# A change to a kernel

A Trainium2 kernel in raw Bass. Each change is traced through the code before it is run; then its result is given, and at the end why.

## The inputs

From the reference program:

~~~python
D_MODEL = 1024
BATCH = 1
SEQ = 256
DEPTH = 2
CTX_LEN = 256
GRID_W = 64
W_FOURIER = D_MODEL // 2
N_FOURIER_GROUPS = 4
W_SSM = D_MODEL // 2
SSM_GROUP = 16
N_SSM_GROUPS = W_SSM // SSM_GROUP
SSM_STATE = 64
DT_MIN = 1e-3
DT_MAX = 1e-1
D_FF = ((8 * D_MODEL // 3 + 255) // 256) * 256
N_EXPERTS = 8
TOP_K = 2
D_FF_EXPERT = 7 * D_MODEL // 2
N_DENSE = (DEPTH + 1) // 2
N_MOE = DEPTH // 2
OFF_SSM = W_FOURIER
OFF_GA = W_FOURIER + W_SSM
OFF_GB = OFF_GA + D_MODEL
IN_COLS = OFF_GB + D_MODEL
EPS = 1e-6
POS_BASE = 10000.0
kernel_name = 'fourier_s5_gated_moe_diffusion_block'
~~~

The reference program's inputs, by name, type and shape:

~~~text
x: float32 [1, 256, 1024]
c: float32 [1, 1024]
ctx: float32 [1, 256, 1024]
c_ctx: float32 [1024]
w_mod: float32 [2, 1024, 6144]
b_mod: float32 [2, 6144]
norm1_g: float32 [2, 1024]
norm2_g: float32 [2, 1024]
w_in: float32 [2, 1024, 3072]
w_four: float32 [2, 512, 1024]
ssm_a_re: float32 [2, 2, 32, 64]
ssm_a_im: float32 [2, 2, 32, 64]
ssm_log_dt: float32 [2, 2, 32]
ssm_b_re: float32 [2, 2, 32, 64, 16]
ssm_b_im: float32 [2, 2, 32, 64, 16]
ssm_c_re: float32 [2, 2, 32, 16, 64]
ssm_c_im: float32 [2, 2, 32, 16, 64]
ssm_d: float32 [2, 512]
w_glu_a: float32 [2, 512, 1024]
w_glu_b: float32 [2, 512, 1024]
w_out: float32 [2, 1024, 1024]
ffn_w_gate: float32 [1, 1024, 2816]
ffn_w_up: float32 [1, 1024, 2816]
ffn_w_down: float32 [1, 2816, 1024]
moe_w_router: float32 [1, 1024, 8]
moe_b_router: float32 [1, 8]
moe_w_gate: float32 [1, 8, 1024, 3584]
moe_w_up: float32 [1, 8, 1024, 3584]
moe_w_down: float32 [1, 8, 3584, 1024]
final_g: float32 [1024]
~~~

## The kernel

This version passes the check below. Parts that the changes do not touch are left out, as marked.

~~~python
from contextlib import ExitStack
import numpy as np
import concourse.bass as bass
from concourse import mybir
F32 = mybir.dt.float32
F32R = mybir.dt.float32r
I32 = mybir.dt.int32
U32 = mybir.dt.uint32
ALU = mybir.AluOpType
ACT = mybir.ActivationFunctionType
AX = mybir.AxisListType
P = 128
D = 1024
KD = D // P
CTX = 256
SEQ = 256
NT = CTX + SEQ
DEPTH = 2
WF = 512
MB = WF // P
CHUNK = 8
NCH = NT // CHUNK
ST = 64
SG = 16
# ... lines 25 to 33 left out
SLOT = 4096
NLAG = 2 * CHUNK - 1
GW = NLAG * SG
ADA_TILES = 12 * DEPTH
MOD_BATCH = (4, 8, 12, ADA_TILES)
FFN_MOD = 12
ITS = 2 * MB
# ... lines 41 to 72 left out
def program(nc, a, out, bps, cks, gds, uds, yds):
    top = ExitStack()
    with top:
        def sem(name):
            return top.enter_context(nc.semaphore(name))
        def sb(stack, name, shape, dt=F32):
            return stack.enter_context(nc.sbuf_tensor(name, shape, dt))
        ps = top.enter_context(nc.psum_tensor("ps", [P, 8, 512], F32))
        con = sb(top, "con", [P, C_N])
        hT = sb(top, "hT", [P, KD, NT])
# ... lines 83 to 100 left out
        raw_in = sem("raw_in")
        params_in = sem("params_in")
# ... lines 103 to 113 left out
        bw_stored = sem("bw_stored")
        c_made = sem("c_made")
        b_masked = sem("b_masked")
        cw_stored = [sem(f"cw_stored{i}") for i in range(2)]
        lags_done = sem("lags_done")
        g_made = sem("g_made")
        g_stored = sem("g_stored")
# ... lines 121 to 125 left out
        sq_ready = sem("sq_ready")
# ... lines 127 to 138 left out
        mix_ready = sem("mix_ready")
# ... lines 140 to 150 left out
        def side(keys):
            for n, key in enumerate(keys):
                b = 4 + n % 4
                bank_of[key] = (b, uses[b])
                uses[b] += 1
                if key[0] == "lag":
                    lag_at[key] = ITS * key[1] + 4 * key[2] + 3
                else:
                    side_order.append(key)
        def blocks_of(l, names):
            return [(n, l, m) for n in names for m in range(4 if n in ("u", "f") else 8)]
        dense([("ss", 0, 0)] + blocks_of(0, ("u", "ga", "f", "gb", "ya", "glub", "glua", "out")) + [("ss", 0, 1)], (0, 1))
        side([("turn", 0, n, r) for n in range(ITS) for r in range(2)])
        side([("lag", 0, mh) for mh in range(2)])
        side([("E", 0, m, d) for m in range(4) for d in range(2)])
        side([("dft1", 0, m, t) for m in range(4) for t in range(4)]
             + [("dft2", 0, m, s) for m in range(4) for s in range(2)])
        side([("Y", 0, mh, c) for mh in range(2) for c in range(2)])
        side([("turn", 1, n, r) for n in range(ITS) for r in range(2)])
        side([("lag", 1, mh) for mh in range(2)])
        ffn_keys = []
        for part, size in enumerate(PARTS):
# ... lines 173 to 184 left out
        def place(key):
            b, n = bank_of[key]
            if key in dense_at:
                return ps[:, b, :], dense_done, bank_free[b], dense_at[key], n
            if key in lag_at:
                return ps[:, b, :], lags_done, bank_free[b], lag_at[key], n
            return ps[:, b, :], side_done, bank_free[b], side_at[key], n
        def bank_for(pe, key):
            bank, _, free, _, n = place(key)
# ... lines 194 to 196 left out
        def arrived(eng, key):
            bank, done, free, i, _ = place(key)
            eng.wait_ge(done, i + 1)
            return bank, free
        def taken(eng, key):
            _, _, free, _, n = place(key)
            eng.wait_ge(free, n + 1)
        ffn_tiles = []
        for part, size in enumerate(PARTS):
            first = part * PARTS[0] // 2
            ffn_tiles += [("ffn_gu", 0, n) for n in range(first, first + size // 2)]
# ... lines 208 to 220 stand in the diff
        stream += [("w_glu_b", 1, 0), ("w_glu_a", 1, 0), ("w_out", 1, 0), ("w_out", 1, 1)]
        moves = stream
        stream = [k for k in stream if k[0] not in ("pack", "toep", "ys")]
        stream_at = {k: i for i, k in enumerate(stream)}
# ... lines 225 to 262 left out
        aT = sb(early, "aT", [P, KD, NT])
        ring = [sb(early, f"ring{i}", [P, SLOT]) for i in range(RING)]
        silu_c = sb(early, "silu_c", [P, KD, 2])
        mid = ExitStack()
        mix = ExitStack()
        zt = sb(mix, "zt", [P, CHUNK, 2, 32])
        lam1 = sb(mix, "lam1", [P, 2, 2 * 32])
# ... lines 270 to 275 stand in the diff
        pack = sb(mix, "pack", [P, MB, NT])
        GR = sb(mix, "GR", [P, 2 * SLOT])
        G2 = GR[:, 0:SLOT].rearrange("p (k t) -> p k t", k=KD)
# ... lines 279 to 284 left out
        zint = sb(par, "zint", [P, 2 * 32], I32)
        par.close()
# ... lines 287 to 294 stand in the diff
        CW0 = sb(work, "CW0", [P, 2, 4, (CHUNK + 1) * SG])
        LB0 = sb(work, "LB0", [P, 4, 2, 32])
        Gs = sb(work, "Gs", [P, 2, GW])
        work.close()
        stage = sb(mix, "stage", [P, MB, NT])
# ... lines 300 to 336 left out
        S = sb(moe, "S", [P, 2, P])
# ... lines 338 to 384 left out
        def _(sp):
            sp.dma_start(silu_c[:], a["cT"]).then_inc(cond_in, 16)
            sp.dma_start(con[:, :], a["con"]).then_inc(inputs_in, 16)
            def ring_load(key):
                n = stream_at[key]
                if n == RING:
                    for t, name in ((bmod, "bmod"), (gains, "gains"), (dskip, "dskip"), (wrt, "wrt"), (brt, "brt")):
                        sp.dma_start(t[:], a[name]).then_inc(inputs_in, 16)
# ... lines 393 to 403 stand in the diff
                        sp.wait_ge(mod_rows_done, before[2] + 1)
                    else:
                        _, done, _, at, _ = place(last_use[before])
                        sp.wait_ge(done, at + 1)
                src = tile_src(key)
                sp.dma_start(ring[n % RING][:, 0:src.shape[-1]], src).then_inc(landed[n % RING], 16)
            def pack_load(l):
                sp.wait_ge(u_stored, 16 * 4 * (l + 1))
# ... lines 412 to 415 left out
            def toep_load(l):
                sp.wait_ge(g_stored, 16 * 2 * (l + 1))
                for m in range(4):
                    _, done, _, at, _ = place(("dft2", l, m, 1))
                    sp.wait_ge(done, at + 1)
# ... lines 421 to 424 left out
            def ys_move(l, mh):
# ... lines 426 to 430 left out
                for j in range(CHUNK):
                    sp.dma_start(dv.rearrange("m (g p) (j c) -> j p (m g) c", p=SG, j=CHUNK)[j],
                                 yv[SG * j:SG * j + SG]).then_inc(y_stored[mh], 16)
                sp.wait_ge(y_stored[mh], 16 * CHUNK * (l + 1))
                sp.dma_start(pack[:, 2 * mh:2 * mh + 2, 0:CHUNK * n], dv.rearrange("m p c -> p m c")).then_inc(ys_in, 16)
# ... lines 436 to 448 left out
            def experts(pas):
                with sp.Fori(0, NE) as e:
                    x = e + NE * pas
                    for t in range(MRING, TILES + MRING):
                        sp.wait_ge(low_done, x * (2 * TILES) + 2 * (t - MRING) + 2)
# ... lines 454 to 457 left out
            sp.wait_ge(dense_done, dense_at[("out", DEPTH - 1, 7)] + 1)
# ... lines 459 to 461 left out
            sp.wait_ge(mlanded[MRING - 1], 16 * (NE * TILES // MRING + 1))
            sp.wait_ge(count_ready, 1)
            most = sp.value_load(cnti[0:1, 0:1], min_val=0, max_val=SEQ)
            with sp.If(most > P):
                experts(1)
                sp.wait_ge(mlanded[MRING - 1], 16 * (2 * NE * TILES // MRING + 1))
            sp.wait_ge(out_ready, 1)
            sp.dma_start(out, fin).then_inc(out_stored, 16)
            sp.wait_ge(out_stored, 16)
        @block.scalar
        def _(act):
            steps = [0]
            def link(ins):
                steps[0] += 1
                ins.then_inc(act_step, 1)
                act.wait_ge(act_step, steps[0])
            for t, n in ((zi, "lam"), (ldt, "ldt")):
                act.dma_start(t[:], a[n]).then_inc(table_in, 16)
            act.dma_start(hT[:], a["xT"]).then_inc(params_in, 16)
            act.dma_start(aT[:, :, 0:SEQ], a["pos"]).then_inc(params_in, 16)
            act.dma_start(raw[:].rearrange("p a r c h -> p (a r c h)"), a["bc"][0]).then_inc(raw_in, 16)
            act.wait_ge(cond_in, 16)
            nc.scalar.activation(silu_c[:], silu_c[:], ACT.Silu).then_inc(silu_c_ready, 1)
            def mod_rows(t):
                act.wait_ge(mod_rows_done, t + 1)
                if t >= 2:
# ... lines 488 to 494 stand in the diff
                    act.wait_ge(u_stored, 16 * 4)
# ... lines 496 to 504 stand in the diff
                                         scale=con[:, C_MC + c:C_MC + c + 1]).then_inc(b_masked, 1)
            def turned(l, n):
                mh, q = n // 4, n % 4
                if l == 1 and n:
                    act.wait_ge(bw_stored, 16 * n)
# ... lines 510 to 514 left out
                if l == 1:
                    for r in range(2):
                        taken(act, ("turn", l, n, r))
# ... lines 518 to 524 stand in the diff
                              CWs[b][:].rearrange("p r g c -> p (r g) c")[:, :, o:o + P]).then_inc(cw_stored[b], 16)
            def store_lags(l, mh):
                act.wait_ge(g_made, 2 * l + mh + 1)
                act.dma_start(gds[l, 2 * mh:2 * mh + 2].rearrange("m p c -> p m c"), Gs[:]).then_inc(g_stored, 16)
            def stage_u(l, m):
# ... lines 530 to 536 stand in the diff
                taken(act, key)
                act.dma_start(uds[l, m], stage[:, m, :]).then_inc(u_stored, 16)
            def stage_y(l, mh):
                n = NCH - HALF_C * l
                for c in range(2):
                    bank, free = arrived(act, ("Y", l, mh, c))
                    if mh == 0 and c == 0 and l == 0:
                        act.wait_ge(cw_stored[0], 16 * 4)
                        act.wait_ge(g_stored, 16 * 2)
# ... lines 546 to 561 left out
            def weights_high(i):
                if i >= len(ffn_tiles):
                    return
                if i >= 2:
                    _, done, _, at, _ = place(last_use[ffn_tiles[i - 2]])
                    act.wait_ge(done, at + 1)
                n_ = stream_at[ffn_tiles[i]]
                act.wait_ge(landed[n_ % RING], 16 * (n_ // RING + 1))
                w_ = tile_src(ffn_tiles[i]).shape[-1]
                nc.scalar.activation(FWH[i % 2][:, 0:w_], ring[n_ % RING][:, 0:w_], ACT.Copy).then_inc(w_high, 1)
# ... lines 572 to 574 left out
            def shift(l, n_):
                lo = CTX if (l, n_) == (1, 1) else 0
                split = (l, n_) == (0, 1)
                for kk in range(KD):
                    act.wait_ge(a_block, KD * (2 * l + n_) + kk + 1)
# ... lines 580 to 584 left out
            for l in range(DEPTH):
                t0 = CTX * l
# ... lines 587 to 596 left out
                if l == 0:
                    for k in range(4):
                        evac(("ga", l, k), G[:, k, t0:NT], ACT.Sigmoid, n)
                        turned(0, 2 * k)
                        turned(0, 2 * k + 1)
                        if k == 1:
                            mod_rows(5)
# ... lines 604 to 626 stand in the diff
                for m in range(4):
                    for s in range(l, 2):
                        evac(("dft2", l, m, s), uF[:, m, s * 256:s * 256 + 256], cols=256)
# ... lines 630 to 643 stand in the diff
                        store_reads(1, m)
                        if m in (5, 7):
# ... lines 646 to 653 stand in the diff
                root("ss", l, 1)
                shift(l, 1)
                if l == 0:
                    ahead = 2
                    for part, size in enumerate(PARTS):
                        m0 = part * PARTS[0]
                        for m in range(m0, m0 + size):
# ... lines 661 to 664 left out
                                hidden_high(m - 1, m0)
                            if m % 2:
# ... lines 667 to 679 stand in the diff
            nc.scalar.activation(wt[:, :, 1:2], wt[:, :, 0:1], ACT.Exp).then_inc(weights_exp, 1)
            for g in range(4):
# ... lines 682 to 691 left out
            def take_high(pas, e, what, dst):
                b, _, u = misc_use(pas, e, what)
                act.wait_ge(misc_done, u + 1)
                nc.scalar.activation(dst, ps[:, 6 + b, :], ACT.Copy).then_inc(misc_high, 1)
            def take_weights(pas, e, par):
                b, _, u = misc_use(pas, e, ("W", 0))
                act.wait_ge(misc_done, u + 1)
                nc.scalar.activation(SWT[:, par, :], ps[:, 6 + b, 0:SEQ], ACT.Copy).then_inc(misc_taken[b], 1)
# ... lines 700 to 741 left out
        def _(dve):
            V = nc.vector
            steps = [0]
            def link(ins):
                steps[0] += 1
                ins.then_inc(dve_step, 1)
                dve.wait_ge(dve_step, steps[0])
# ... lines 749 to 758 stand in the diff
            def exp_to(dst, x, n, r, w, ti, cols):
# ... lines 760 to 762 left out
                link(V.tensor_scalar(n[:, c], n[:, c], 1.4426950408889634, BIG, ALU.mult, ALU.add))
# ... lines 764 to 824 left out
            link(V.tensor_tensor(z[3], z[3], z[7], ALU.add))
            link(V.tensor_tensor(wv[:, 0, :], z[3], d1, ALU.mult))
            link(V.tensor_tensor(z[3], li, are, ALU.mult))
# ... lines 828 to 833 stand in the diff
                A_r, A_i = zt[:, k0 - 1:k1, 0, :], zt[:, k0 - 1:k1, 1, :]
# ... lines 835 to 843 left out
            def tables(l):
# ... lines 845 to 848 left out
                V.tensor_copy(L8[:, 0:2, :], zt[:, CHUNK - 1])
# ... lines 850 to 858 stand in the diff
                wr, wi = (wv[:, r, 32 * l:32 * l + 32].unsqueeze(2).to_broadcast([P, 32, SG]) for r in range(2))
                br, bi = raw[:, 0, 0], raw[:, 0, 1]
# ... lines 861 to 865 left out
                V.tensor_tensor(bi, x3, x4, ALU.add).then_inc(bbar_ready, 1)
# ... lines 867 to 885 left out
            def in_powers(l, n):
                d, b, back = n % 2, (n % 2 if l == 0 else 0), 2 - l
                c0 = 8 * (n // 2) + 4 * d
                if n >= back:
                    for r in range(2):
                        _, done, _, at, _ = place(("turn", l, n - back, r))
                        dve.wait_ge(done, at + 1)
                v = BPs[b][:].rearrange("p r g (j h) -> p r g j h", h=SG)
                j0 = 0 if d else CHUNK - 1
                for r in range(2):
                    V.tensor_copy(v[:, r, :, j0, :], raw[:, 0, r, c0:c0 + 4, :])
                js = slice(1, CHUNK) if d else slice(0, CHUNK - 1)
                ks = list(range(1, CHUNK)) if d else list(range(CHUNK - 1, 0, -1))
# ... lines 899 to 905 stand in the diff
                        dve.wait_ge(u_stored, 16 * 4)
# ... lines 907 to 915 stand in the diff
                V.tensor_scalar(v[:, 1, :, q0, :], raw[:, 1, 1, c0:c0 + 4, :], -1.0, None, ALU.mult)
                qs = slice(1, CHUNK + 1) if d else slice(0, CHUNK)
                ks = list(range(1, CHUNK + 1)) if d else list(range(CHUNK, 0, -1))
                spread(l, n, 1, [v[:, r, :, qs, :] for r in range(2)], ks).then_inc(c_made, 1)
                dve.wait_ge(c_made, ITS * l + n + 1)
            def lag_rows(l, mh):
                key = ("lag", l, mh)
                if 2 * l + mh:
                    dve.wait_ge(g_stored, 16 * (2 * l + mh))
                bank, free = arrived(dve, key)
                V.tensor_copy(Gs[:].rearrange("p m c -> p (m c)"), bank[:, 0:2 * GW]).then_inc(free, 1)
                taken(dve, key)
                o = SG * (CHUNK - 1)
                for m in range(2):
                    last = V.scalar_tensor_tensor(Gs[:, m, o:o + SG], con[:, C_E16:C_E16 + SG],
                                                  dskip[:, l, 2 * mh + m:2 * mh + m + 1], Gs[:, m, o:o + SG],
                                                  ALU.mult, ALU.add)
                last.then_inc(g_made, 1)
            def mod_columns(n_):
                lo, hi = (MOD_BATCH[n_ - 1] if n_ else 0), MOD_BATCH[n_]
                dve.wait_ge(mod_cols_done, hi)
                V.tensor_tensor(modf[:, 4 * lo:4 * hi, :],
                                ps[:, 3, 8 * lo:8 * hi].rearrange("p (a c) -> p a c", c=2),
                                bmodf[:, 4 * lo:4 * hi].unsqueeze(2).to_broadcast([P, 4 * (hi - lo), 2]),
                                ALU.add).then_inc(mod_cols_taken, 1)
                dve.wait_ge(mod_cols_taken, n_ + 1)
# ... lines 942 to 946 left out
            def square(m, lo):
                V.tensor_tensor(aT[:, m, lo:NT], hT[:, m, lo:NT], hT[:, m, lo:NT], ALU.mult).then_inc(sq_ready, 1)
            def norm(l, n_):
# ... lines 950 to 958 left out
                if (l, n_) == (0, 1):
                    for kk in range(KD):
                        dve.wait_ge(a_high, kk + 1)
                        for s_ in range(2):
                            v = slice(256 * s_, 256 * s_ + 256)
# ... lines 964 to 969 stand in the diff
                    dve.wait_ge(w_high, i + 1)
                    V.tensor_tensor(ringl[s_][:, 0:w_], ring[s_][:, 0:w_], FWH[i % 2][:, 0:w_].bitcast(F32),
                                    ALU.subtract).then_inc(w_low, 1)
# ... lines 973 to 987 left out
            for l in range(DEPTH):
                t0 = CTX * l
                n_ = NT - t0
# ... lines 991 to 994 left out
                if l == 0:
# ... lines 996 to 1013 stand in the diff
                UN = 8
                sb0 = scans[0]
                with dve.Fori(0, NCH // UN) as i:
                    for u in range(UN):
                        now = H[:, bass.ds(i * UN + u, 1), :, :].rearrange("p o r c -> p (o r) c")
# ... lines 1019 to 1024 left out
                        V.tensor_tensor(sc1[:], sc1[:], nxt, ALU.add).then_inc(scan_step, 1)
                        dve.wait_ge(scan_step, sb0 + i * (4 * UN) + 4 * u + 3)
                        V.tensor_tensor(nxt, sc1[:], sc2[:], ALU.add).then_inc(scan_step, 1)
                    dve.wait_ge(scan_step, sb0 + i * (4 * UN) + 4 * UN)
# ... lines 1029 to 1034 stand in the diff
                        in_powers(1, m)
                    taken(dve, ("ga", l, m))
                    bank, free = arrived(dve, ("ya", l, m))
                    V.tensor_tensor(G[:, m, t0:NT], G[:, m, t0:NT], bank[:, 0:n_], ALU.mult).then_inc(free, 1)
                if l == 0:
                    for k in range(ITS):
                        out_powers(1, k)
                        if k in (4, 7):
                            lag_rows(1, k // 5)
                for m in range(8):
                    taken(dve, ("glub", l, m))
                    taken(dve, ("gb", l, m))
# ... lines 1047 to 1058 stand in the diff
                norm(l, 1)
                if l == 0:
                    ahead = 2
# ... lines 1062 to 1095 left out
            V.tensor_tensor(sel[:], oh[:, :, 0, :], oh[:, :, 1, :], ALU.add).then_inc(sel_ready, 1)
# ... lines 1097 to 1126 left out
            def take_low(pas, e, what, x, high, low):
                b, _, u = misc_use(pas, e, what)
# ... lines 1129 to 1133 left out
            def scatter(pas, e, j):
                b, _, u = misc_use(pas, e, ("S", j))
# ... lines 1136 to 1145 left out
            def experts(pas):
# ... lines 1147 to 1183 left out
                b, n, _ = misc_use(pas, "after", ("S", 3))
# ... lines 1185 to 1189 left out
            V.tensor_tensor(fin, hT[:, :, CTX:NT], hT[:, :, CTX:NT], ALU.mult).then_inc(sq_ready, 1)
# ... lines 1191 to 1194 left out
            V.tensor_tensor(fin, fin,
                            gains[:, 4, :].unsqueeze(2).to_broadcast([P, KD, SEQ]), ALU.mult).then_inc(out_ready, 1)
        @block.tensor
        def _(pe):
            mm = nc.tensor.matmul
            def mod_sums(t):
                n = stream_at[("mod", 0, t)]
                pe.wait_ge(landed[n % RING], 16 * (n // RING + 1))
                if t:
                    pe.wait_ge(mod_rows_taken, t)
                wv = ring[n % RING][:].rearrange("p (k c) -> p k c", k=KD)
                for k in range(KD):
                    g = 32 * (k % 4)
                    last = mm(ps[g:g + 2, 2, :], silu_c[:, k, :], wv[:, k, :],
                              start=(k < 4), stop=(k >= 4), skip_group_check=True)
                last.then_inc(mod_rows_done, 1)
            def mod_turn(t):
                pe.wait_ge(mod_rows_taken, t + 1)
                if t in MOD_BATCH:
                    pe.wait_ge(mod_cols_taken, MOD_BATCH.index(t) + 1)
                for q in range(4):
                    last = mm(ps[:, 3, 8 * t + 2 * q:8 * t + 2 * q + 2], mrow[:, t % 2, P * q:P * q + P],
                              con[:, C_SEL:C_SEL + 2], start=True, stop=True)
                last.then_inc(mod_cols_done, 1)
            def turn(l, n):
                b = n % 2 if l == 0 else 0
                pe.wait_ge(powers_made, ITS * l + n + 1)
                for r in range(2):
                    bank = bank_for(pe, ("turn", l, n, r))
                    for g in range(4):
# ... lines 1225 to 1231 stand in the diff
                bank = bank_for(pe, ("lag", l, mh)) if q == 0 else place(("lag", l, mh))[0]
                o = GW * (q // 2) + (SG * (CHUNK - 1) if q % 2 else 0)
                s_ = 0 if q % 2 else SG
                for r in range(2):
                    for g in range(4):
                        rows = slice(32 * g, 32 * g + 32)
                        last = mm(bank[rows, o:o + P], LBs[b][:, g, r, :], CWs[b][:, r, g, s_:s_ + P],
                                  start=(q == 0 and r == 0), stop=(q == 3 and r == 1), skip_group_check=True)
                last.then_inc(lags_done, 1)
# ... lines 1241 to 1251 left out
            def slot(key):
                n = stream_at[key]
                pe.wait_ge(landed[n % RING], 16 * (n // RING + 1))
                return ring[n % RING]
            def product(key, pairs, cols=NT, blocks=None):
                bank = bank_for(pe, key)
                for k, (w, x) in enumerate(pairs):
                    if blocks:
                        pe.wait_ge(blocks[0], blocks[1] + k + 1)
                    last = mm(bank[:, 0:cols], w, x, start=(k == 0), stop=(k == len(pairs) - 1))
                last.then_inc(place(key)[1], 1)
            def split_product(key, wh, wl, xh, xl, n, blocks, tile):
# ... lines 1264 to 1275 left out
                last.then_inc(place(key)[1], 1)
            def sums(l, n):
                lo = CTX if (l, n) == (1, 1) else 0
                bank = bank_for(pe, ("ss", l, n))
                for k in range(KD):
                    pe.wait_ge(sq_ready, KD * (2 * l + n) + k + 1)
                    last = mm(bank[:, lo:NT], ones, aT[:, k, lo:NT], start=(k == 0), stop=(k == KD - 1))
                last.then_inc(dense_done, 1)
            for l in range(DEPTH):
                t0 = CTX * l
                n_ = NT - t0
                sums(l, 0)
                w = slot(("w_in", l, 1))[:].rearrange("p (k c) -> p k c", k=KD)
                for m in range(4):
                    product(("u", l, m), [(w[:, k, P * m:P * m + P], aT[:, k, :]) for k in range(KD)],
# ... lines 1291 to 1315 stand in the diff
                if l == 0:
                    for n in (ITS - 2, ITS - 1):
                        for r in range(2):
                            taken(pe, ("turn", 0, n, r))
                for m in range(4):
# ... lines 1321 to 1323 left out
                    for d in range(2):
                        bank = bank_for(pe, ("E", l, m, d))
                        for g in range(4):
                            for r in range(2):
                                o = (2 * g + r) * NCH
                                for c in range(2):
# ... lines 1330 to 1333 left out
                                        u_ = u_.rearrange("p (s c) -> p s c", s=2)[:, :, ::-1]
                                        o_ = o_.rearrange("p (s c) -> p s c", s=2)
# ... lines 1336 to 1344 stand in the diff
                        product(("dft1", l, m, t), [(uF[:, m, P * t:P * t + P], con[:, C_CS:C_CS + 256])], 256)
                for m in range(4):
                    for s in range(l, 2):
                        pairs = []
                        for k in range(2):
                            t = 2 * s + k
                            taken(pe, ("dft1", l, m, t))
                            pairs += [(Q[:, t, m, 0:P], con[:, C_CN + 256 * k:C_CN + 256 * k + 256]),
# ... lines 1353 to 1365 stand in the diff
                    if mh == 0:
                        pe.wait_ge(toep_in, 16 * CHUNK * (l + 1))
# ... lines 1368 to 1391 left out
                w = slot(("w_four", l, 0))[:].rearrange("p (k c) -> p k c", k=MB)
                for m in range(4):
                    taken(pe, ("dft2", l, m, 1))
                for m in range(8):
                    product(("ya", l, m), [(w[:, k, P * m:P * m + P], uF[:, k, t0:NT]) for k in range(MB)], n_)
# ... lines 1397 to 1425 stand in the diff
                if l == 0:
                    for i_, (name, _, t) in enumerate(ffn_tiles):
                        pe.wait_ge(w_high, i_ + 1)
                        part = int(name[-1]) if name[-1] in "01" else None
                        w_ = tile_src(ffn_tiles[i_]).shape[-1]
# ... lines 1431 to 1438 left out
                        else:
                            if t == 0:
                                pe.wait_ge(hid_low, sum(PARTS[:part + 1]))
                            wh, wl = (v.rearrange("p (k c) -> p k c", k=PARTS[part])
                                      for v in (FWH[i_ % 2][:, 0:w_], low))
                            for m in range(2):
# ... lines 1445 to 1454 stand in the diff
                              start=(k == 0), stop=(k == KD - 1))
            last.then_inc(logits_done, 1)
# ... lines 1457 to 1471 left out
            def misc(pas, e, what):
                b, n, _ = misc_use(pas, e, what)
# ... lines 1474 to 1502 left out
            def experts(pas):
# ... lines 1504 to 1508 left out
                for g in range(2):
                    b, n, _ = misc_use(pas, "before", ("G", g))
                    pe.wait_ge(misc_taken[b], n + 1)
                with pe.Fori(0, NE // 2) as i:
                    for par in range(2):
                        e = i * 2 + par
                        x = e + NE * pas
                        for t, (kind, c) in enumerate(moe_order):
                            buf = (par + t) % 2
                            high = x * (2 * TILES) + 2 * t
                            if kind == "down":
# ... lines 1520 to 1522 left out
                                b, n, _ = misc_use(pas, e, ("T", c))
                                pe.wait_ge(misc_taken[b], n + 1)
                            else:
# ... lines 1526 to 1529 left out
                                if kind == "gate" and c == 0 and par:
                                    for g in range(2):
                                        b, n, _ = misc_use(pas, e - 1, ("G", g))
# ... lines 1533 to 1569 left out
                    for g in range(2):
                        b, n, _ = misc_use(pas, e, ("G", g))
# ... lines 1572 to 1579 left out
            pe.wait_ge(sq_ready, 2 * DEPTH * KD + 1)
# ... lines 1581 to 1647 left out
~~~

## The check

Each version is built for the chip and then run in the instruction-level simulator with its race detector on. The run must end, and the outputs must be finite and agree with the reference within bounds. A version can fail by a data race, a semaphore race, a deadlock, NaN or inf, wrong values, a read of memory that it has not written, or a refusal by the build. The simulator fills memory that was never written with NaN and refuses most reads of bytes that still belong to an earlier tile.

## Change 1, to the kernel above

~~~diff
--- before.py
+++ after.py
@@ -208,13 +208,13 @@
             ffn_tiles += [("ffn_down" + str(part), 0, n) for n in range(4)]
         def mods(*ts):
             return [("mod", 0, t) for t in ts]
-        stream = mods(0, 1, 2, 3) + [("w_in", 0, 1)] + mods(4) + [("w_in", 0, 2), ("pack", 0, 0)] + mods(5)
-        stream += [("w_in", 0, 3)] + mods(6) + [("w_in", 0, 0)] + mods(7) + [("w_in", 0, 4), ("w_in", 0, 5)]
-        stream += [("toep", 0, 0), ("ck", 0, 0), ("ck", 0, 1), ("w_four", 0, 0)] + mods(8)
-        stream += [("ys", 0, 0), ("ys", 0, 1), ("w_glu_b", 0, 0)] + mods(9) + [("w_glu_a", 0, 0)] + mods(10)
-        stream += [("w_out", 0, 0)] + mods(11) + [("w_out", 0, 1)]
+        stream = mods(0, 1, 2, 3) + [("w_in", 0, 1)] + mods(4) + [("w_in", 0, 2)] + mods(5) + [("w_in", 0, 3), ("pack", 0, 0)]
+        stream += mods(6) + [("w_in", 0, 0)] + mods(7) + [("w_in", 0, 4)] + mods(8) + [("w_in", 0, 5)] + mods(9)
+        stream += [("ck", 0, 0), ("toep", 0, 0), ("ck", 0, 1), ("w_four", 0, 0)] + mods(10)
+        stream += [("ys", 0, 0), ("ys", 0, 1), ("w_glu_b", 0, 0)] + mods(11) + [("w_glu_a", 0, 0)]
+        stream += [("w_out", 0, 0), ("w_out", 0, 1)]
         for i, key in enumerate(ffn_tiles):
-            stream += [key] + (mods(FFN_MOD + i) if FFN_MOD + i < ADA_TILES else [])
+            stream += [key] + (mods(FFN_MOD + i - 1) if 0 < i <= ADA_TILES - FFN_MOD else [])
         stream += [("w_in", 1, 1), ("w_in", 1, 0), ("bp", 1, 0), ("pack", 1, 0), ("bp", 1, 1)]
         stream += [("w_in", 1, n) for n in (2, 3, 4, 5)]
         stream += [("toep", 1, 0), ("ck", 1, 0), ("ck", 1, 1), ("w_four", 1, 0), ("ys", 1, 0), ("ys", 1, 1)]
@@ -270,6 +270,10 @@
         wv = sb(mix, "wv", [P, 2, 2 * 32])
         raw = sb(mix, "raw", [P, 2, 2, 32, SG])
         tmp = sb(mix, "tmp", [P, 32 * SG])
+        work1 = ExitStack()
+        CW1 = sb(work1, "CW1", [P, 2, 4, (CHUNK + 1) * SG])
+        LB1 = sb(work1, "LB1", [P, 4, 2, 32])
+        work1.close()
         BP0 = sb(mix, "BP0", [P, 2, 4, P])
         BWs = sb(mix, "BWs", [P, 4, 2, P])
         G = sb(mix, "G", [P, KD, NT])
@@ -287,8 +291,6 @@
         uF = sb(mix, "uF", [P, MB, NT])
         prep = ExitStack()
         BP1 = sb(prep, "BP1", [P, 2, 4, P])
-        CW1 = sb(prep, "CW1", [P, 2, 4, (CHUNK + 1) * SG])
-        LB1 = sb(prep, "LB1", [P, 4, 2, 32])
         prep.close()
         H = sb(mix, "H", [P, NCH + 1, 2, 32])
         work = ExitStack()
@@ -393,11 +395,8 @@
                 if key[0] == "bp":
                     sp.wait_ge(bw_stored, 16 * 4 * (key[2] + 1))
                 if key[0] == "ck":
-                    if key[1] == 0:
-                        for b in range(2):
-                            sp.wait_ge(cw_stored[b], 16 * 2 * (key[2] + 1))
-                    else:
-                        sp.wait_ge(cw_stored[0], 16 * (4 + 4 * (key[2] + 1)))
+                    for b in range(2):
+                        sp.wait_ge(cw_stored[b], 16 * (4 * key[1] + 2 * (key[2] + 1)))
                 if n >= RING:
                     before = stream[n - RING]
                     if before[0] == "mod":
@@ -488,7 +487,7 @@
                     act.wait_ge(mod_cols_done, t - 1)
                 nc.scalar.activation(mrow[:, t % 2, :], ps[:, 2, :], ACT.Copy).then_inc(mod_rows_taken, 1)
             def masked(l, n):
-                b = n % 2 if l == 0 else 0
+                b = n % 2
                 c0 = 8 * (n // 2) + 4 * (n % 2)
                 act.wait_ge(bbar_ready, l + 1)
                 if l == 0 and n == 0:
@@ -496,9 +495,10 @@
                 if l == 1 and n == 0:
                     for mh in range(2):
                         act.wait_ge(y_stored[mh], 16 * CHUNK)
-                back = 2 - l
-                if n >= back:
-                    act.wait_ge(lags_done, ITS * l + n - back + 1)
+                if l == 1 and n == 1:
+                    act.wait_ge(bw_stored, 16 * ITS)
+                if n >= 2:
+                    act.wait_ge(lags_done, ITS * l + n - 1)
                 for c in range(2):
                     nc.scalar.activation(LBs[b][:].rearrange("p g r (c h) -> p c r g h", c=2)[:, c],
                                          raw[:, 0, :, c0:c0 + 4, :], ACT.Copy,
@@ -518,7 +518,7 @@
                     act.dma_start(bps[mh][:, D * q:D * q + D], BWs[:].rearrange("p g r c -> p (g r c)"))\
                         .then_inc(bw_stored, 16)
             def store_reads(l, n):
-                b = n % 2 if l == 0 else 0
+                b = n % 2
                 o = 0 if n % 2 == 0 else SG
                 act.wait_ge(c_made, ITS * l + n + 1)
                 act.dma_start(cks[2 * l + n // 4][:, D * (n % 4):D * (n % 4) + D].rearrange("p (a c) -> p a c", a=8),
@@ -530,7 +530,7 @@
                 key = ("u", l, m)
                 bank, free = arrived(act, key)
                 if l == 1 and m == 0:
-                    act.wait_ge(cw_stored[0], 16 * (4 + ITS))
+                    act.wait_ge(cw_stored[0], 16 * ITS)
                     act.wait_ge(g_stored, 16 * 4)
                 nc.scalar.activation(stage[:, m, :].rearrange("p (j c) -> p j c", j=CHUNK),
                                      bank.rearrange("p (c j) -> p j c", j=CHUNK), ACT.Copy).then_inc(free, 1)
@@ -604,23 +604,13 @@
                     masked(0, 0)
                     masked(0, 1)
                     for k in range(4, 8):
-                        i = 2 * (k - 4)
                         evac(("ga", l, k), G[:, k, t0:NT], ACT.Sigmoid, n)
-                        store_reads(0, i)
-                        store_reads(0, i + 1)
-                        if k == 7:
-                            store_lags(0, 0)
-                        if i + 2 < ITS:
-                            masked(0, i + 2)
-                            masked(0, i + 3)
-                    mod_rows(6)
-                    act.wait_ge(b_masked, 2 * ITS)
-                    act.dma_start(raw[:].rearrange("p a r c h -> p (a r c h)"), a["bc"][1]).then_inc(raw_in, 16)
+                        if k == 5:
+                            mod_rows(6)
                 for m in range(4):
                     evac(("f", l, m), uF[:, m, t0:NT], cols=n)
-                if l == 0:
-                    store_lags(0, 1)
-                    mod_rows(7)
+                    if l == 0 and m == 1:
+                        mod_rows(7)
                 for m in range(4):
                     for t in range(2 * l, 4):
                         evac(("dft1", l, m, t), Q[:, t, m, :], cols=2 * P)
@@ -630,14 +620,30 @@
                 if l == 1:
                     for m in range(8):
                         evac(("ga", l, m), G[:, m, t0:NT], ACT.Sigmoid, n)
+                if l == 0:
+                    mod_rows(8)
                 for m in range(8):
                     evac(("gb", l, m), G2[:, m, t0:NT], ACT.Sigmoid, n)
+                    if l == 0 and m < 4:
+                        for i in range(2 * m, 2 * m + 2):
+                            store_reads(0, i)
+                        if m == 3:
+                            store_lags(0, 0)
+                        for i in range(2 * m + 2, 2 * m + 4):
+                            if i < ITS:
+                                masked(0, i)
+                    if l == 0 and m == 4:
+                        store_lags(0, 1)
+                        act.wait_ge(b_masked, 2 * ITS)
+                        act.dma_start(raw[:].rearrange("p a r c h -> p (a r c h)"), a["bc"][1]).then_inc(raw_in, 16)
+                    if l == 0 and m == 5:
+                        mod_rows(9)
                 stage_y(l, 0)
                 stage_y(l, 1)
                 if l == 0:
                     for m in range(8):
                         turned(1, m)
-                    mod_rows(8)
+                    mod_rows(10)
                 for m in range(8):
                     if l == 0:
                         masked(1, m)
@@ -646,8 +652,6 @@
                             store_lags(1, m // 6)
                     evac(("glub", l, m), aT[:, m, t0:NT], ACT.Sigmoid, n)
                 if l == 0:
-                    mod_rows(9)
-                    mod_rows(10)
                     mod_rows(11)
                     weights_high(0)
                     weights_high(1)
@@ -667,13 +671,13 @@
                                 if m == m0 + size - 1:
                                     hidden_high(m, m0)
                                 weights_high(ahead)
-                                if FFN_MOD + ahead - 2 < ADA_TILES:
-                                    mod_rows(FFN_MOD + ahead - 2)
+                                if 3 <= ahead < ADA_TILES - FFN_MOD + 3:
+                                    mod_rows(FFN_MOD + ahead - 3)
                                 ahead += 1
                         for t in range(4):
                             weights_high(ahead)
-                            if FFN_MOD + ahead - 2 < ADA_TILES:
-                                mod_rows(FFN_MOD + ahead - 2)
+                            if 3 <= ahead < ADA_TILES - FFN_MOD + 3:
+                                mod_rows(FFN_MOD + ahead - 3)
                             ahead += 1
             act.sem_inc(ye_ready, 2)
             act.wait_ge(top_ready, 1)
@@ -749,10 +753,6 @@
             link(V.memset(epst[:], EPS))
             link(V.memset(ps[:, 2, :], 0.0))
             dve.sem_inc(mod_bank_zero, 1)
-            dve.wait_ge(params_in, 2 * 16)
-            link(V.tensor_tensor(hT[:, :, CTX:NT], hT[:, :, CTX:NT], aT[:, :, 0:SEQ], ALU.add))
-            for m in range(KD):
-                V.tensor_tensor(aT[:, m, :], hT[:, m, :], hT[:, m, :], ALU.mult).then_inc(sq_ready, 1)
             dve.wait_ge(table_in, 2 * 16)
             z = [zs[:, k, :] for k in range(14)]
             BIG = 12582912.0
@@ -828,6 +828,10 @@
             link(V.tensor_tensor(z[7], l1, aim, ALU.mult))
             link(V.tensor_tensor(z[3], z[3], z[7], ALU.subtract))
             link(V.tensor_tensor(wv[:, 1, :], z[3], d1, ALU.mult))
+            dve.wait_ge(params_in, 2 * 16)
+            link(V.tensor_tensor(hT[:, :, CTX:NT], hT[:, :, CTX:NT], aT[:, :, 0:SEQ], ALU.add))
+            for m in range(KD):
+                V.tensor_tensor(aT[:, m, :], hT[:, m, :], hT[:, m, :], ALU.mult).then_inc(sq_ready, 1)
             dve.wait_ge(inputs_in, 6 * 16)
             def power(k0, k1, by):
                 cnt_ = k1 - k0 + 1
@@ -850,9 +854,7 @@
                 V.tensor_scalar(L8[:, 2, :], zt[:, CHUNK - 1, 1, :], -1.0, None, ALU.mult)
                 dve.wait_ge(raw_in, 16 * (l + 1))
                 if l:
-                    for r in range(2):
-                        _, done, _, at, _ = place(("turn", 0, ITS - 2, r))
-                        dve.wait_ge(done, at + 1)
+                    dve.wait_ge(cw_stored[1], 16 * 4)
                 flat = BP0[:].rearrange("p r g c -> p (r g c)")
                 x1, x2, x3, x4 = (v.rearrange("p (c h) -> p c h", h=SG)
                                   for v in (tmp[:], rms[:], flat[:, 0:512], flat[:, 512:1024]))
@@ -899,7 +901,7 @@
                 spread(l, n, 0, [v[:, r, :, js, :] for r in range(2)], ks).then_inc(powers_made, 1)
                 dve.wait_ge(powers_made, ITS * l + n + 1)
             def out_powers(l, n):
-                d, b, back = n % 2, (n % 2 if l == 0 else 0), 2 - l
+                d, b = n % 2, n % 2
                 c0 = 8 * (n // 2) + 4 * d
                 if n == 0:
                     if l == 0:
@@ -907,9 +909,15 @@
                     else:
                         for mh in range(2):
                             dve.wait_ge(y_stored[mh], 16 * CHUNK)
-                if n >= back:
-                    dve.wait_ge(lags_done, ITS * l + n - back + 1)
-                    dve.wait_ge(cw_stored[b], 16 * (n // 2 if l == 0 else 4 + n))
+                if n == 1:
+                    for r in range(2):
+                        _, done, _, at, _ = place(("turn", l, ITS - 1, r))
+                        dve.wait_ge(done, at + 1)
+                    if l == 1:
+                        dve.wait_ge(bw_stored, 16 * ITS)
+                if n >= 2:
+                    dve.wait_ge(lags_done, ITS * l + n - 1)
+                    dve.wait_ge(cw_stored[b], 16 * (4 * l + n // 2))
                 v = CWs[b][:].rearrange("p r g (k h) -> p r g k h", h=SG)
                 q0 = 0 if d else CHUNK
                 V.tensor_copy(v[:, 0, :, q0, :], raw[:, 1, 0, c0:c0 + 4, :])
@@ -964,6 +972,7 @@
                             last = V.scalar_tensor_tensor(aTl[:, kk, v], aT[:, kk, v], modv[:, 0, 24 + kk, s_:s_ + 1],
                                                           aTh[:, kk, v].bitcast(F32), ALU.add, ALU.subtract)
                         last.then_inc(a_ready, 1)
+                    weights_low(1)
             def weights_low(i):
                 if i < len(ffn_tiles):
                     s_, w_ = stream_at[ffn_tiles[i]] % RING, tile_src(ffn_tiles[i]).shape[-1]
@@ -996,18 +1005,13 @@
                     tables(0)
                     for k in range(ITS):
                         in_powers(0, k)
-                    for k in range(ITS):
-                        out_powers(0, k)
-                        if k == 5:
-                            lag_rows(0, 0)
-                    lag_rows(0, 1)
-                link(V.memset(H[:, 0], 0.0))
                 for m in range(4):
                     for d in range(2):
                         bank, free = arrived(dve, ("E", l, m, d))
                         c0 = 8 * m + 4 * d
                         V.tensor_copy(H[:, 1:NCH + 1, :, c0:c0 + 4],
                                       bank.rearrange("p (g r c) -> p c r g", g=4, r=2)).then_inc(free, 1)
+                link(V.memset(H[:, 0], 0.0))
                 taken(dve, ("E", l, 3, 1))
                 l8r = L8[:, 0:1, :].to_broadcast([P, 2, 32])
                 l8x = L8[:, 1:3, :]
@@ -1029,6 +1033,11 @@
                 scans[0] = sb0 + 4 * NCH
                 if l == 0:
                     mod_columns(1)
+                    for k in range(ITS):
+                        out_powers(0, k)
+                        if k == 5:
+                            lag_rows(0, 0)
+                    lag_rows(0, 1)
                     tables(1)
                 for m in range(8):
                     if l == 0:
@@ -1047,12 +1056,17 @@
                     bank, free = arrived(dve, ("glua", l, m))
                     V.tensor_tensor(aT[:, m, t0:NT], aT[:, m, t0:NT], bank[:, 0:n_], ALU.mult).then_inc(free, 1)
                     taken(dve, ("glua", l, m))
-                    link(V.tensor_tensor(G2[:, m, t0:NT], G2[:, m, t0:NT], aT[:, m, t0:NT], ALU.mult))
+                    g2 = G2[:, m, t0:NT].rearrange("p (c j) -> p c j", j=CHUNK)
+                    link(V.tensor_tensor(g2, g2, aT[:, m, t0:NT].rearrange("p (j c) -> p c j", j=CHUNK)[:, :, ::-1], ALU.mult))
                     V.tensor_tensor(G[:, m, t0:NT], G[:, m, t0:NT], G2[:, m, t0:NT], ALU.add).then_inc(mix_ready, 1)
+                if l == 0:
+                    for b in range(2):
+                        dve.wait_ge(cw_stored[b], 16 * ITS)
+                    dve.wait_ge(g_stored, 16 * 4)
                 for m in range(8):
                     residual(("out", l, m), l, m, 16, t0)
-                    if l == 0 and m in (3, 6):
-                        weights_low(m // 5)
+                    if l == 0 and m == 3:
+                        weights_low(0)
                 if l == 0:
                     mod_columns(2)
                     norm_gain(0, 1)
@@ -1225,7 +1239,7 @@
                         last = nc.tensor.transpose(bank[:, P * g:P * g + P], BPs[b][:, r, g, :], ident)
                     last.then_inc(side_done, 1)
             def lags(l, n):
-                b = n % 2 if l == 0 else 0
+                b = n % 2
                 mh, q = n // 4, n % 4
                 pe.wait_ge(c_made, ITS * l + n + 1)
                 pe.wait_ge(b_masked, 2 * (ITS * l + n + 1))
@@ -1291,25 +1305,25 @@
                             blocks=(a_ready, KD * 2 * l) if m == 0 else None)
                     if l == 0 and m == 1:
                         mod_sums(4)
+                def gate_a(k):
+                    w = slot(("w_in", l, 2 + k // 4))[:].rearrange("p (k c) -> p k c", k=KD)
+                    product(("ga", l, k), [(w[:, q, P * (k % 4):P * (k % 4) + P], aT[:, q, t0:NT]) for q in range(KD)], n_)
                 if l == 0:
                     mod_turn(4)
-                    for k in range(8):
-                        w = slot(("w_in", l, 2 + k // 4))[:].rearrange("p (k c) -> p k c", k=KD)
-                        product(("ga", l, k), [(w[:, q, P * (k % 4):P * (k % 4) + P], aT[:, q, :]) for q in range(KD)])
-                        for i in range(2):
-                            if k < 4:
-                                turn(0, 2 * k + i)
-                            else:
-                                lags(0, 2 * (k - 4) + i)
+                    for k in range(4):
+                        gate_a(k)
+                        turn(0, 2 * k)
+                        turn(0, 2 * k + 1)
                         if k == 1:
                             mod_sums(5)
                         if k == 2:
                             mod_turn(5)
-                    mod_sums(6)
                 def fourier_in():
                     wf = slot(("w_in", l, 0))[:].rearrange("p (k c) -> p k c", k=KD)
                     for m in range(4):
                         product(("f", l, m), [(wf[:, k, P * m:P * m + P], aT[:, k, t0:NT]) for k in range(KD)], n_)
+                        if l == 0 and m == 1:
+                            mod_sums(7)
                 if l == 1:
                     fourier_in()
                 pe.wait_ge(pack_in, 16 * CHUNK * (l + 1))
@@ -1336,9 +1350,13 @@
                                     last = mm(o_, w[:, d, g, r, rows], u_, start=True, stop=True)
                         last.then_inc(side_done, 1)
                 if l == 0:
+                    for k in range(4, 8):
+                        gate_a(k)
+                        if k == 5:
+                            mod_sums(6)
                     mod_turn(6)
                     fourier_in()
-                    mod_sums(7)
+                    mod_turn(7)
                 for m in range(4):
                     taken(pe, ("f", l, m))
                     for t in range(2 * l, 4):
@@ -1353,13 +1371,22 @@
                                       (Q[:, t, m, P:2 * P], con[:, C_SN + 256 * k:C_SN + 256 * k + 256])]
                         product(("dft2", l, m, s), pairs, 256)
                 if l == 0:
-                    mod_turn(7)
+                    mod_sums(8)
                 for name, tile in ((("gb", 4),) if l == 0 else (("ga", 2), ("gb", 4))):
                     for h in range(2):
                         w = slot(("w_in", l, tile + h))[:].rearrange("p (k c) -> p k c", k=KD)
                         for m in range(4):
                             product((name, l, 4 * h + m),
                                     [(w[:, k, P * m:P * m + P], aT[:, k, t0:NT]) for k in range(KD)], n_)
+                            if l == 0 and h == 0:
+                                if m == 0:
+                                    mod_turn(8)
+                                lags(0, 2 * m)
+                                lags(0, 2 * m + 1)
+                            if l == 0 and (h, m) == (1, 1):
+                                mod_sums(9)
+                        if l == 0 and h == 1:
+                            mod_turn(9)
                 n = NCH - HALF_C * l
                 for mh in range(2):
                     w = slot(("ck", l, mh))[:].rearrange("p (m d r g c) -> p m d r g c", m=2, d=2, r=2, g=4)
@@ -1397,29 +1424,26 @@
                     if l == 0:
                         turn(1, m)
                 if l == 0:
-                    mod_sums(8)
-                    mod_turn(8)
-                ys_in_order = [pack[:, k, 0:CHUNK * n].rearrange("p (j c) -> p c j", j=CHUNK)[:, :, ::-1] for k in range(MB)]
+                    mod_sums(10)
                 for name in ("glub", "glua"):
                     w = slot(("w_" + name[:3] + "_" + name[3], l, 0))[:].rearrange("p (k c) -> p k c", k=MB)
                     pe.wait_ge(ys_in, 16 * 2 * (l + 1))
                     for m in range(8):
-                        product((name, l, m), [(w[:, k, P * m:P * m + P], ys_in_order[k]) for k in range(MB)], n_)
+                        product((name, l, m), [(w[:, k, P * m:P * m + P], pack[:, k, 0:CHUNK * n]) for k in range(MB)], n_)
                         if l == 0 and name == "glub":
                             lags(1, m)
-                    if l == 0:
-                        mod_sums(9 if name == "glub" else 10)
-                        mod_turn(9 if name == "glub" else 10)
+                        if l == 0 and name == "glub" and m == 0:
+                            mod_turn(10)
+                    if l == 0 and name == "glub":
+                        mod_sums(11)
+                if l == 0:
+                    mod_turn(11)
                 pe.wait_ge(mix_ready, 8 * l + 8)
                 for h in range(2):
                     w = slot(("w_out", l, h))[:].rearrange("p (k c) -> p k c", k=KD)
                     for m in range(4):
                         product(("out", l, 4 * h + m),
                                 [(w[:, k, P * m:P * m + P], G[:, k, t0:NT]) for k in range(KD)], n_)
-                    if l == 0 and h == 0:
-                        mod_sums(11)
-                if l == 0:
-                    mod_turn(11)
                 sums(l, 1)
                 if l == 1:
                     pe.wait_ge(a_ready, 4 * KD)
@@ -1445,10 +1469,10 @@
                                 split_product((name[4:], l, 2 * t + m), wh[:, :, P * m:P * m + P],
                                               wl[:, :, P * m:P * m + P], hidh, hidl, PARTS[part],
                                               None, i_ + 1)
-                        if i_ and FFN_MOD + i_ <= ADA_TILES:
-                            mod_turn(FFN_MOD + i_ - 1)
-                        if FFN_MOD + i_ < ADA_TILES:
-                            mod_sums(FFN_MOD + i_)
+                        if 1 < i_ <= ADA_TILES - FFN_MOD + 1:
+                            mod_turn(FFN_MOD + i_ - 2)
+                        if 0 < i_ <= ADA_TILES - FFN_MOD:
+                            mod_sums(FFN_MOD + i_ - 1)
             for t in range(2):
                 for k in range(KD):
                     last = mm(ps[:, 7, NE * t:NE * t + NE], aT[:, k, CTX + P * t:CTX + P * t + P], wrt[:, k, :],
~~~

### Trace

1. Hunks in order.
   - Stream: mods 8 to 11 earlier, `pack` after `w_in 3`, `ck 0 0` before `toep`, FFN mods shifted by one.
   - `CW1`, `LB1` move from `prep` (over `H`) to `work1` (over what follows `tmp`: `BP0`, `BWs`).
   - SP `ck` waits use both `cw_stored` semaphores.
   - `masked`, `store_reads`, `stage_u`: two buffers in both layers, with a new `bw_stored` wait.
   - ACT order: layer-0 stores, the first lag store and masks 2 to 7 move from the `ga` loop, and the second lag store from after the `f` loop, to the `gb` loop; `mod_rows` re-spread.
   - DVE: the `hT`/`aT` squares move later; `tables(1)` waits on `cw_stored[1]`; `out_powers` gets new waits; `out_powers(0)` and `lag_rows(0)` move after the scan; the `H[:, 0]` memset follows the E copies; the glu product reads a permuted `aT`; waits precede `residual`.
   - PE: `lags(0)` move from the second half of `ga` to the first half of `gb`, after E, dft1 and dft2; `ga` 4 to 7 follow E; mods moved; glu products take unpermuted `pack`.

2. Stream against PE order. Ring indices: mods 0-3 are 0-3, `w_in 1` 4, mod4 5, `w_in 2` 6, mod5 7, `w_in 3` 8, mod6 9, `w_in 0` 10, mod7 11, `w_in 4` 12, mod8 13, `w_in 5` 14, mod9 15. PE calls `mod_sums(8)` before the first `gb`, so it uses 13 before 12. Does SP block? The load of 13 waits for 13-RING, which is not 12 for any ring of two or more slots. The value of RING is left out. `pack_load` waits `u_stored` ≥ 64, raised by `stage_u`, whose input `w_in 1` is loaded earlier; `w_in 3` is now queued before it. Nothing circular shows.

3. `work1` aliasing. `CW1` is 2*4*144*4 = 4608 B and `LB1` is 1024 B, 5632 B in all. `BP0` and `BWs` are 4096 B each, so `G` is not touched. Does `out_powers(0, 1)` overwrite `BP0` while PE reads it? It waits for both halves of `("turn", l, ITS - 1, r)`, and the side queue counts in PE order, so turn 6's read of `BP0` is finished too. In layer 1, `bw_stored` ≥ 128 covers the DMA reads of `BWs`, for DVE and for `masked(1, 1)`. All eight stores are issued by `turned(1, m)` before ACT reaches `masked(1, 1)`.

4. `tables(1)` writes scratch into `BP0`, over `CW1`. Are its readers finished? The stores are: `cw_stored[1]` ≥ 64 counts all four odd ones. PE's last read is `lags(0, 7)`; `lag_rows(0, 1)` precedes on DVE and `arrived` waits `lags_done` ≥ 8. The reload of `raw` is behind `b_masked` ≥ 16 and `store_lags(0, 1)`, hence behind the DVE reads in `out_powers(0)`.

5. The `H[:, 0]` memset over `BP1` now follows the E arrivals, so PE's turns are complete. The moved squares still follow `params_in` ≥ 32, and `sums(0, 0)` simply waits longer on `sq_ready`.

6. Lags handshake inside `gb`. `masked(0, 2)` wants `lags_done` ≥ 1, and `lags(0, 0)` wants `c_made` ≥ 1 and `b_masked` ≥ 2, both available from earlier work. `out_powers(0, 2)` wants `lags_done` ≥ 1 and `cw_stored[0]` ≥ 16, from `store_reads(0, 0)` after `gb` 0. In a middle trip, `store_lags(0, 0)` at m = 3 wants `lag_rows(0, 0)`, gated on four lags, issued at `gb` m = 0 and 1. The handshake itself advances, provided PE gets there.

7. Does PE get there? PSUM bank turns are numbered by calls the diff leaves unchanged: `side([("turn", 0, n, r) ...])`, then `side([("lag", 0, mh) ...])`, then `side([("E", 0, m, d) ...])`. In `side`, `b = 4 + n % 4`, `bank_of[key] = (b, uses[b])` and `uses[b] += 1` run for lag keys as well; only the completion index is separate (`lag_at`).
   - The 16 turns give banks 4 to 7 four uses each, numbers 0 to 3, taking the side list as starting from zero; an offset would shift all alike.
   - `("lag", 0, 0)`: bank 4, use 4. `("lag", 0, 1)`: bank 5, use 4.
   - `("E", 0, 0, 0)`: bank 4, use 5. `("E", 0, 0, 1)`: bank 5, use 5. `("E", 0, 1, 0)`: bank 6, use 4.

8. How is the number used? `bank_for` unpacks `bank, _, free, _, n = place(key)`; its remaining three lines are left out. The printed `taken` waits `free` ≥ n + 1 for "this use released", so the producer of use n needs n earlier releases, `free` ≥ n. No other use of `free` and `n` fits a producer that must not overwrite an unread bank.

9. Counts at the first E. PE passes all turns, and `taken(pe, ("turn", 0, n, r))` for n = 6, 7 confirms their release. `bank_free[4]` is then 4. `bank_for(pe, ("E", 0, 0, 0))` needs 5. The fifth release of bank 4 is the evacuation in `lag_rows(0, 0)`: `V.tensor_copy(Gs..., bank[:, 0:2 * GW]).then_inc(free, 1)`.

10. Could that release come first? `lag_rows(0, 0)` needs `lags_done` ≥ 4, from PE's `lags(0, 0)` to `lags(0, 3)`, which now stand in the `gb` loop after every E, dft1 and dft2. PE runs its stream in order and is blocked at E. DVE is also before it: `arrived(dve, ("E", 0, 0, 0))` precedes the scan and the moved `out_powers(0, k)` loop. Thus E waits for lag, and lag stands behind E on two engines. In the earlier order `lags(0, ...)` ran in the `ga` loop before E, so PE order matched the numbering. Could another release on bank 4 fill in? The later releases there (E, dft1, dft2, Y and what comes after) all follow this E on PE. No substitute exists.

11. Remaining places. Layer 1 keeps turn, then lag, in both the numbering and PE order. The dense list keeps `u`, `ga`, `f`, `gb`, matching PE. In glu, output column (j c) of unpermuted `pack` is read on DVE as `"p (j c) -> p c j"` with `[:, :, ::-1]`, the same permutation formerly applied to the PE input, so values agree. The FFN mods shift consistently: the stream has mod 12+i-1 after tile i, and PE sums it at the same i. Whether `FWH` overlaps `CW1` cannot be told, as its allocation is left out.

12. Weighing. The buffer moves carry their waits, and no race shows in the printed lines. The circular wait on bank 4 is on every schedule and is met at the first E product of layer 0, before any output. The only unseen link is the body of `bank_for`, whose unpacked names leave little room. The forecast is a deadlock: PE at `bank_free[4]` ≥ 5, DVE at `side_done` for E, and ACT, SP and the rest behind them.

Verdict before the run: it deadlocks (chance of passing: 4 in 100).

### Result

The version deadlocked.

~~~text
DeadlockException: Deadlock detected!
simulate(): machine quiescent with 51 timeline(s) still parked — deadlock:
  core 0 I-12926: parked on SemWait { wait: SyncWait { sync_type: semaphore, id: 96, ant_name: Some("barrier_Pool_Activation_PE_DVE_SP_gather"), wait_mode: sem_ge_imm, wait_value: Some(4), wait_reg: None }, receive_overhead_ns: 8 }
  core 0 I-2684: parked on SemWait { wait: SyncWait { sync_type: semaphore, id: 142, ant_name: Some("side_done"), wait_mode: sem_ge_imm, wait_value: Some(17), wait_reg: None }, receive_overhead_ns: 7 }
  core 0 I-5703: parked on SemWait { wait: SyncWait { sync_type: semaphore, id: 147, ant_name: Some("bank_free4"), wait_mode: sem_ge_imm, wait_value: Some(5), wait_reg: None }, receive_overhead_ns: 29 }
[cut]
~~~

## Trying a fix

Steps 7 to 10 found it: PE is parked on bank_free4 ≥ 5 and DVE on side_done ≥ 17, the first E after 16 turns; the rest is cut. The layer-0 lag turns must be numbered where PE now takes them, after dft2 and before Y.

~~~diff
--- before.py
+++ after.py
@@ -162,8 +162,8 @@
         dense([("ss", 0, 0)] + blocks_of(0, ("u", "ga", "f", "gb", "ya", "glub", "glua", "out")) + [("ss", 0, 1)], (0, 1))
         side([("turn", 0, n, r) for n in range(ITS) for r in range(2)])
-        side([("lag", 0, mh) for mh in range(2)])
         side([("E", 0, m, d) for m in range(4) for d in range(2)])
         side([("dft1", 0, m, t) for m in range(4) for t in range(4)]
              + [("dft2", 0, m, s) for m in range(4) for s in range(2)])
+        side([("lag", 0, mh) for mh in range(2)])
         side([("Y", 0, mh, c) for mh in range(2) for c in range(2)])
         side([("turn", 1, n, r) for n in range(ITS) for r in range(2)])
~~~

The first E now needs four releases of bank 4, which the turns give. The lags keep banks 4 and 5 with use number 12, after six dft uses, and Y keeps number 13 on those two banks. `lag_at` and the order of `side_done` stay. The gb loop's handshake advances on the printed waits. The remaining risk is a fault hidden until now in the reused buffers, chiefly the left-out place of `FWH`, or in the re-spread mods. Chance of passing: 77 in 100.

The patched version failed with a data race.

~~~text
RaceCondition: Single-core race (core 0)
WRITE(FWH0) without proper synchronization with prior op READ(GR) which is DVE instruction #733, but this WRITE is only synchronized with DVE instructions through #731.
Prior Instruction I-3308 : DVE TensorTensor wait:S[dve_step]>=149 out=[dt.float32@G_set+2560:[[4096, 128], [1, 512]]] in=[dt.float32@G_set+2560:[[4096, 128], [1, 512]], dt.float32@GR_set+2560:[[8192, 128], [1, 512]]] op=AluOpType.add  update:S[mix_ready]++1
Current Instruction I-1028 : ACT Activation wait:S[landed1]>=144 out=[dt.float32r@FWH0_set:[[4096, 128], [1, 4096]]] in=[dt.float32@ring1_set:[[4096, 128], [1, 4096]], 0, 1, 0] func=ActivationFunctionType.Copy  update:S[w_high]++1
~~~

### A second try, on top of the first

The deadlock is gone; a race that it hid shows. ACT's I-1028, `weights_high(0)`, writes `FWH0` while DVE's #733 reads `GR` at +2560, which is `G2` block 5 in the sum that raises `mix_ready`. ACT's order reaches only #731, the glua 5 evacuation. landed1 ≥ 144 means the ninth load of slot 1: stream index 25 with three slots, so it waited only for index 22, `w_glu_a`. Its last product, glua 7, needs just the bank that glua 5 released. Before the change, `mod_sums(11)` stood behind out 3, and index 22 was `w_out` 0, so both followed PE's `mix_ready` wait. The restreaming removed both. ACT must now wait for all eight sums itself. `weights_high(1)`, index 26, still follows out 3 through `w_out` 0, index 23.

~~~diff
--- before.py
+++ after.py
@@ -654,4 +654,5 @@
                 if l == 0:
                     mod_rows(11)
+                    act.wait_ge(mix_ready, 8)
                     weights_high(0)
                     weights_high(1)
~~~

The eighth `mix_ready` follows every layer-0 read of `G2` on DVE, including blocks 5 to 7. No cycle arises: ACT has by then evacuated all of glub and taken mod 11, and DVE's sums need nothing later from it. Layer 1's increments come long after the wait. The risk is `FWH1`: its write formerly followed out 7 and now only out 3; its place is left out, though likely beside `FWH0`. Another hidden fault is possible too. Chance of passing: 77 in 100.

The patched version passed the check.

The run confirms both patches together: no deadlock, no race, right values, though the patched version was not run on a chip. The wait adds the missing order between DVE's sums and ACT's write, so it cures the race. It keeps the whole change. That `FWH1` lies beside `FWH0` stays a guess at left-out lines, but this run reports no fault there.

## Why change 1 failed

A use of a PSUM bank waits for all earlier-numbered releases of that bank. The rule comes from the code and the first message. Before the change, PE issued the layer-0 lags before E, as `side` numbers them.

The second fault has its own rule: a write over reused memory whose last reader is on another engine needs a wait that reaches that reader, and waits kept for other work cover that reader only while the order they carry still reaches it. For `GR`, mod 11 and the ring load had carried that order through PE's `mix_ready` wait.

A chip would hang too (not run); the Trainium skill's page on debugging hangs names unsatisfiable semaphore waits as a cause.

The trace in hindsight. The forecast of a deadlock was right, by the real cause. Steps 7 to 10 decided it, and they hold.

Step 8 inferred the left-out body of `bank_for`, and step 7 took the count as starting from zero; the first message settles both. Step 2 left RING unknown; the second message, with stream index 25, fits three slots.

Step 11 left the placement of `FWH` open, and step 12 saw no race in the printed lines. The second run showed one, on `GR` under `FWH0`. The trace did not follow what moving `mod_sums(11)` and the ring tiles did to `weights_high(0)`. The deadlock came too early for the first run to show it; the patched version passed with both faults mended.

To carry over. When work on a shared PSUM bank is moved within an engine's program, recount the bank's use numbers from the list that assigns them, and check that each earlier-numbered use can be issued and released without anything that stands behind the later one's wait. When loads or sums are moved in a stream, check also which writes over reused memory relied on their waits.
